# A change to a kernel

A Trainium2 kernel in raw Bass. Each change is traced through the code before it is run; then its result is given, and at the end why.

## The inputs

From the reference program:

~~~python
D_MODEL = 1024
BATCH = 1
SEQ = 128
DEPTH = 2
DEC_BATCH = 1
DEC_SEQ = 256
PAST_LEN = 128
GRID_W = 64
EPS = 1e-6
MLA_HEADS = 16
Q_RANK = 384
KV_RANK = 128
NOPE_DIM = 64
ROPE_DIM = 32
V_DIM = 64
ROPE_THETA = 10000.0
Q_BLOCK = 128
SSD_HEADS = 16
SSD_HEAD_DIM = 64
SSD_INNER = SSD_HEADS * SSD_HEAD_DIM
SSD_GROUPS = 2
SSD_STATE = 128
SSD_CONV_W = 5
SSD_CHUNK = 128
SSD_XBC = SSD_INNER + 2 * SSD_GROUPS * SSD_STATE
CONV_CH = 1024
CONV_W = 31
PEER_HEADS = 8
PEER_DQ = 256
N_KEYS = 128
N_EXPERTS = N_KEYS * N_KEYS
PEER_TOPK = 16
PEER_BLOCK = 128
N_BRANCH = 3
OFF_CQ = 0
OFF_CKV = OFF_CQ + Q_RANK
OFF_KR = OFF_CKV + KV_RANK
OFF_Z = OFF_KR + ROPE_DIM
OFF_XBC = OFF_Z + SSD_INNER
OFF_DT = OFF_XBC + SSD_XBC
OFF_GLU = OFF_DT + 2 * SSD_HEADS
N_IN = OFF_GLU + 2 * CONV_CH
kernel_name = "hybrid_mla_ssd_conv_peer_diffusion_step"
~~~

The reference program's inputs, by name, type and shape:

~~~text
x_prompt: float32 [1, 128, 1024]
x_sample: float32 [1, 256, 1024]
c: float32 [1, 1024]
cache_ckv: float32 [1, 2, 128, 128]
cache_krope: float32 [1, 2, 128, 32]
state_ssd_fwd: float32 [1, 2, 16, 64, 128]
state_ssd_bwd: float32 [1, 2, 16, 64, 128]
c_ctx: float32 [1024]
w_mod: float32 [2, 1024, 6144]
b_mod: float32 [2, 6144]
g_norm1: float32 [2, 1024]
g_norm2: float32 [2, 1024]
w_in: float32 [2, 1024, 5184]
w_gate: float32 [2, 1024, 3072]
b_gate: float32 [2, 3072]
g_q_norm: float32 [2, 384]
w_uq: float32 [2, 384, 1536]
g_kv_norm: float32 [2, 128]
w_ukv: float32 [2, 128, 2048]
w_attn_out: float32 [2, 1024, 1024]
ssd_conv_w: float32 [2, 5, 1536]
ssd_conv_b: float32 [2, 1536]
ssd_dt_bias: float32 [2, 2, 16]
ssd_a_log: float32 [2, 2, 16]
ssd_d: float32 [2, 16]
g_ssd_norm: float32 [2, 1024]
w_ssd_out: float32 [2, 1024, 1024]
cv_dw_w: float32 [2, 31, 1024]
cv_dw_b: float32 [2, 1024]
cv_ln_g: float32 [2, 1024]
cv_ln_b: float32 [2, 1024]
w_cv_pw2: float32 [2, 1024, 1024]
w_out: float32 [2, 1024, 1024]
w_peer_q: float32 [2, 1024, 2048]
peer_keys: float32 [2, 2, 128, 128]
peer_u: float32 [2, 16384, 1024]
peer_v: float32 [2, 16384, 1024]
g_final: float32 [1024]
~~~

## The kernel

This version passes the check below. Parts that the changes do not touch are left out, as marked.

~~~python
import math
from contextlib import ExitStack
import numpy as np
import concourse.bass as bass
from concourse import mybir
ALU = mybir.AluOpType
ACT = mybir.ActivationFunctionType
AX = mybir.AxisListType
F32 = mybir.dt.float32
U32 = mybir.dt.uint32
P = 128
D = 1024
KD = D // P
DEPTH = 2
T = 3
TOK = T * P
EPS = 1e-6
HEADS, NOPE, ROPE, VD = 16, 64, 32, 64
QK = NOPE + ROPE
# ... lines 20 to 25 left out
PH, TOPK, NKEYS = 8, 16, 128
SLOTS = PH * TOPK
# ... lines 28 to 35 left out
V_GQ, V_CW, V_CB, V_UW, V_UB, V_LG, V_LB, V_GS, V_BG = 0, 3, 63, 75, 323, 331, 339, 347, 355
# ... lines 37 to 40 left out
C_ID, C_TF, C_TB, C_ONE, C_RC, C_RS, C_IOTA, C_EPS = 0, 128, 256, 384, 512, 576, 640, 656
N_CONST = 658
BANKS = 8
class Groups:
    def __init__(self):
        self.names, self.by, self.banks, self.before = [], [], [], []
        self.rotation, self.turn, self.held = list(range(BANKS)), 0, {}
    def rotate(self, banks):
        self.rotation, self.turn = list(banks), 0
    def add(self, name, by):
        b = self.rotation[self.turn % len(self.rotation)]
        self.turn += 1
        self.names.append(name)
        self.by.append(by)
        self.banks.append(b)
        self.before.append(self.held.get(b))
# ... lines 57 to 59 left out
    def close(self):
        self.index = {n: i for i, n in enumerate(self.names)}
        assert len(self.index) == len(self.names)
        count = {}
        self.nth = []
        for by in self.by:
            count[by] = count.get(by, 0) + 1
            self.nth.append(count[by])
    def bank(self, name):
        return self.banks[self.number(name)]
# ... lines 70 to 77 left out
def first_norm_order():
    tiles = [(t, c) for t in range(T) for c in range(2)]
    for n in range(FIRST - 1):
        yield "mod", n
    for i in tiles[:5]:
        yield "n1", i
    yield "mod", FIRST - 1
    yield "n1", tiles[5]
SSD_UNITS = [(0, 0), (0, 1), (1, 0), (2, 1), (2, 0), (1, 1)]
def attention_order():
    for i in range(HEADS + 3):
        if i < HEADS:
            yield "K", i
            yield "QT", i
        if 0 <= i - 1 < HEADS:
            yield "SA", i - 1
            yield "SB", i - 1
        if 0 <= i - 2 < HEADS:
            yield "PA", i - 2
            yield "PB", i - 2
        if 0 <= i - 3 < HEADS:
            yield "PV", i - 3
def ssd_order():
    units = [(t, d, g) for t, d in SSD_UNITS for g in range(SG)]
    for i in range(len(units) + 1):
        if i < len(units):
            yield "AB0", units[i]
            yield "AB1", units[i]
        if i in LATE_UNITS:
            yield "MOD", LATE_SSD[1 + LATE_UNITS.index(i)]
        if i >= 1:
            u = units[i - 1]
            yield "YD", u
            if u[0] > 0:
                yield "YO", u
            if state_of(u):
                yield "CS", u
# ... lines 115 to 119 left out
def plan():
    G = Groups()
    chunks, last = [], {}
    def use(chunk, group):
        if chunk not in last:
            chunks.append(chunk)
        last[chunk] = group
# ... lines 127 to 129 left out
    for what, i in first_norm_order():
        if what == "mod":
# ... lines 132 to 169 left out
    for step, h in attention_order():
# ... lines 171 to 184 left out
    for step, u in ssd_order():
# ... lines 186 to 220 left out
    for step, t, i in expert_order():
# ... lines 222 to 224 left out
        if step == "PERM":
            G.add(("perm", t, i), "dve")
        if step == "SPREAD":
            for c in range(2):
                G.add(("spread", t, i, c), "act")
        if step == "SCORES":
            G.add(("ps", t, i), "act")
    G.close()
    return G, chunks, last, acc
# ... lines 234 to 244 stand in the diff
    for n, (r, q, a) in enumerate(gather_order(t)):
        if at.get(a) is None or quads[at[a]] != (r, a):
            at[a] = len(quads)
            quads.append((r, a))
            first.append(n)
            last.append(n)
        last[at[a]] = n
    return quads, first, last
def spread_of(t):
    quads, first, last = spreads(t)
    out = []
    for n, (r, q, a) in enumerate(gather_order(t)):
        out.append(max(u for u in range(len(quads)) if quads[u] == (r, a) and first[u] <= n))
    return out
PARTS = [(0, 0), (0, 1), (1, None), (2, None)]
PART_PIECES = 10
QUERIES_FIRST, QUERIES = 4, (4, 3, 2, 2, 1)
ROW_OF = [0, 1, 2, 3, 4, 5, 0, 1, 2, 3, 4, 5, 0, 1, 6, 7, 2, 3, 4, 5]
while len(ROW_OF) < T * SLOTS:
    ROW_OF += [8, 9, 0, 1, 6, 7, 2, 3, 4, 5]
ROW_OF = ROW_OF[:T * SLOTS]
def use_before(own):
    return max((n for n in range(own) if ROW_OF[n] == ROW_OF[own]), default=None)
def expert_order():
# ... lines 269 to 285 stand in the diff
            for u in range(len(quads)):
                if first[u] // BATCH == b + 1:
                    yield "SPREAD", t, u
# ... lines 289 to 296 stand in the diff
class Sems:
    def __init__(self, nc, names):
        self.all = {n: nc.alloc_semaphore(n) for n in names}
    def __getitem__(self, name):
        return self.all[name]
    def span(self):
        ids = [s.num for s in self.all.values()]
        assert max(ids) - min(ids) + 1 == len(ids)
        return range(min(ids), max(ids) + 1)
# ... lines 306 to 312 left out
class Kernel:
    def __init__(self, nc, io):
        self.nc, self.io = nc, io
        self.G, self.chunks, self.last, self.acc_before = plan()
        self.C = nc.alloc_sbuf_tensor("consts", [P, N_CONST], F32)
# ... lines 318 to 320 left out
        self.vec = nc.alloc_sbuf_tensor("vec", [P, N_VEC], F32)
# ... lines 322 to 335 left out
        self.S = Sems(nc, NAMES + [f"weights_landed{i}" for i in range(RING)])
    def at(self, off, *shape):
        n = int(np.prod(shape))
        assert off + n <= self.pool_n, (off, shape)
        v = self.arena[:, self.ring0 + off:self.ring0 + off + n]
        if len(shape) == 2:
            v = v.rearrange("p (a b) -> p a b", a=shape[0])
        if len(shape) == 3:
            v = v.rearrange("p (a b c) -> p a b c", a=shape[0], b=shape[1])
        return v
# ... lines 346 to 349 left out
    def place(self, chunk):
        n = self.chunks.index(chunk)
        return (n % RING if n < len(self.chunks) - 1 else RING) * CHUNK
    def weights(self, chunk, k, n):
        s = self.place(chunk)
        return self.arena[:, s:s + k * n].rearrange("p (k n) -> p k n", k=k)
    def load_weights(self, sp, l, upto):
        io = self.io
        while self.loaded < min(upto, len(self.chunks)):
            n = self.loaded
            kind, i = self.chunks[n]
            if n >= RING and n < len(self.chunks) - 1:
                sp.wait_ge(self.S["psum_full"], self.G.number(self.last[self.chunks[n - RING]]) + 1)
# ... lines 363 to 365 left out
            s = self.place(self.chunks[n])
            src = src[bass.ds(l, 1), i].rearrange("a p n -> p (a n)")
# ... lines 368 to 376 left out
    def bank(self, name):
        return self.ps[self.G.bank(name)]
    def wait_bank(self, pe, name):
        assert self.G.names[self.pe_at] == name, (self.G.names[self.pe_at], name)
        self.pe_at += 1
        old = self.G.reused(name)
        if old is not None:
            self.wait_taken(pe, old)
# ... lines 385 to 390 left out
        ins.then_inc(self.S["psum_full"], 1)
    def took(self, ins, name):
        by, n = self.G.taken(name)
        self.takes[by] += 1
        assert self.takes[by] == n, (name, self.takes[by], n)
        ins.then_inc(self.S[by + "_took"], 1)
NAMES = ["perm_in", "masks","psum_full", "act_took", "dve_took", "norm_took", "dve_step", "act_step", "pool_step", "loads", "loads2",
         "loads3", "stores", "mod_scaled", "mod_stored", "stats_sq", "stats_var", "stats_sqrt", "h_ready",
# ... lines 399 to 405 stand in the diff
    nc, S, io = K.nc, K.S, K.io
    rows = K.at(0, FIRST * 512)
    brow = K.at(2048, FIRST * 512)
    grow = K.at(4096, D)
    sq = K.at(5120, D)
    mcol = K.at(6144, 2 * KD, 2)
    steps = Steps(S["dve_step"])
    K.dve_steps = steps
    with nc.Block() as block:
        @block.sync
        def _(sp):
            sp.dma_start(K.cT.rearrange("p a b -> p (a b)"), io["c_rows"]).then_inc(S["ctx_loads"], 16)
            K.load_weights(sp, l, 2)
            sp.dma_start(brow[0:2, :], io["mod_rows"][bass.ds(l, 1), 0:FIRST * 512].to_broadcast([2, FIRST * 512])).then_inc(S["loads"], 16)
            sp.dma_start(grow[0:2, :], io["mod_rows"][bass.ds(l, 1), 6 * D:7 * D].to_broadcast([2, D])).then_inc(S["loads"], 16)
            K.load_weights(sp, l, FIRST)
            sp.dma_start(K.vec[:, :], io["vecs"][bass.ds(l, 1)].rearrange("a p n -> p (a n)")).then_inc(S["loads2"], 16)
            sp.dma_start(K.row[:, :], io["rows"][bass.ds(l, 1), :].to_broadcast([P, N_ROW])).then_inc(S["loads2"], 16)
            K.load_weights(sp, l, FIRST + 3)
        @block.scalar
        def _(act):
# ... lines 427 to 430 left out
            for t in range(T):
                name = ("n1", t, 0)
                K.wait_full(act, name)
                for k in range(4):
                    ins = nc.scalar.activation(K.hT[:, k, t * P:(t + 1) * P], K.bank(name)[:, k * P:(k + 1) * P], ACT.Identity,
                                               scale=mcol[:, KD + k, min(t, 1):min(t, 1) + 1], bias=mcol[:, k, min(t, 1):min(t, 1) + 1])
                K.took(ins, name)
        @block.tensor
        def _(pe):
            pe.wait_ge(S["silu_c"], 1)
            for what, i in first_norm_order():
                if what == "mod":
# ... lines 443 to 458 left out
        def _(dve):
# ... lines 460 to 463 left out
            for n in range(FIRST):
# ... lines 465 to 471 left out
                dve.wait_ge(S["dve_step"], k)
# ... lines 473 to 495 left out
class LateModulation:
    def __init__(self, K, r, bias, gain):
        self.K, self.r, self.bias, self.gain = K, r, bias, gain
# ... lines 499 to 501 left out
    def load_bias(self, sp, l, n):
        K = self.K
# ... lines 504 to 506 left out
        sp.dma_start(self.bias, rows[bass.ds(l, 1), n * 512:(n + 1) * 512].to_broadcast([2, 512])).then_inc(K.S["bias_landed"], 16)
        if self.scales(n):
            g = 7 * D + (n - 8) * 512
            sp.dma_start(self.gain, rows[bass.ds(l, 1), g:g + 512].to_broadcast([2, 512])).then_inc(K.S["bias_landed"], 16)
    def store(self, sp, n):
        K = self.K
# ... lines 513 to 515 left out
        K = self.K
# ... lines 517 to 524 left out
        K = self.K
        K.wait_taken(pool, ("mod", n))
        pool.wait_ge(K.S["bias_landed"], 16 * sum(1 + self.scales(i) for i in range(FIRST, n + 1)))
        ins = K.nc.gpsimd.tensor_tensor(self.r, self.r, self.bias, ALU.add)
# ... lines 529 to 533 left out
def spread(io, v):
    t = io["mod_scratch"]
    return bass.AP(tensor=t.tensor, offset=v * D, ap=[[0, P], [6 * D, 2], [1, D]])
def norm_act_stats(K, act, sq, which, before=0):
    nc, S = K.nc, K.S
# ... lines 539 to 546 left out
def norm_stats_dve(K, dve, which, before=0):
    nc, S = K.nc, K.S
# ... lines 549 to 553 left out
    dve.wait_ge(S["dve_step"], K.dve_steps(nc.vector.reciprocal(r, r)))
def norm_apply_dve(K, dve, mrow, srow, tiles):
    nc, S = K.nc, K.S
    for t in tiles:
# ... lines 558 to 560 left out
        dve.wait_ge(S["dve_step"], n)
        nc.vector.tensor_tensor(K.h2(t), K.h2(t), srow[:, c, :], ALU.add).then_inc(S["h_ready"], 1)
def norm2_act_take(K, act, tiles):
    for t in tiles:
        for c in range(2):
            name = ("n2", t, c)
            K.wait_full(act, name)
            K.took(K.nc.scalar.copy(K.hT[:, 4 * c:4 * c + 4, t * P:(t + 1) * P],
# ... lines 569 to 584 left out
def taps(K, dve, dst, src, wcol, bcol, width, length, m, done, ms):
    nc, S = K.nc, K.S
    before = {}
    for k in range(width):
        for j in ms:
            o, i = dst[:, j, :], src[:, j % m, k:k + length]
            w = K.vec[:, wcol + width * j + k:wcol + width * j + k + 1]
            if k:
                dve.wait_ge(S["dve_step"], before[j])
# ... lines 594 to 600 left out
            else:
                ins.then_inc(S[done], 1)
            yield
def project_in(K, l):
    nc, S, io = K.nc, K.S, K.io
# ... lines 606 to 609 left out
    steps = K.dve_steps
    with nc.Block() as block:
# ... lines 612 to 615 left out
        def _(pool):
            for a, b in ((0, 2), (2 + P, 4 + P), (XIN - 2, XIN)):
                nc.gpsimd.memset(xin[:, :, a:b], 0.0)
            for a, b in ((0, 15), (15 + P, 30 + P), (UIN - 15, UIN)):
                last = nc.gpsimd.memset(uin[:, :, a:b], 0.0)
            last.then_inc(S["pads"], 1)
# ... lines 622 to 654 left out
        def _(act):
# ... lines 656 to 666 left out
            act.wait_ge(S["pads"], 1)
# ... lines 668 to 688 left out
        def _(dve):
            dve.wait_ge(S["pads"], 1)
# ... lines 691 to 703 left out
def attention(K, l):
    nc, S, io = K.nc, K.S, K.io
# ... lines 706 to 718 left out
    tmp = K.at(off + 10880 + T * QK, HEADS * ROPE)
    mx = K.at(off + 15488, 2, 4)
    sm = K.at(off + 15496, 2, 4)
    steps = K.dve_steps
# ... lines 723 to 725 left out
    with nc.Block() as block:
# ... lines 727 to 731 left out
        def _(sp):
            late.load_bias(sp, l, LATE_ATTENTION[0])
            sp.dma_start(ckvT[:, P:2 * P], io["cache_kvT"][bass.ds(l, 1)].rearrange("a p n -> p (a n)")).then_inc(S["ctx_loads"], 16)
            sp.dma_start(krT[NOPE:QK, P:2 * P], io["cache_krT"][bass.ds(l, 1)].rearrange("a p n -> p (a n)")).then_inc(S["ctx_loads"], 16)
            sp.dma_start(io["new_krope"][bass.ds(l, 1)].rearrange("a p n -> p (a n)"), krdt[:, 0, 0:ROPE]).then_inc(S["stores"], 16)
            sp.wait_ge(S["kv_ready"], 3)
            sp.dma_start(io["new_ckv"][bass.ds(l, 1)].rearrange("a p n -> p (a n)"), cqkv[:, 0, Q_RANK:512]).then_inc(S["stores"], 16)
# ... lines 739 to 882 left out
        def _(dve):
# ... lines 884 to 887 left out
            dve.wait_ge(S["dve_step"], steps(nc.vector.reciprocal(st[:, 16:22], st[:, 16:22])))
# ... lines 889 to 895 left out
            def rope(src, dst, scratch, heads, t, last=None):
                C = K.C[:, C_RC + 32 * (t - 1):C_RC + 32 * t].rearrange("p (a b n) -> p a b n", a=2, b=2)
                Z = K.C[:, C_RS + 32 * (t - 1):C_RS + 32 * t].rearrange("p (a b n) -> p a b n", a=2, b=2)
# ... lines 899 to 905 left out
                dve.wait_ge(S["dve_step"], n)
                n = steps(nc.vector.tensor_tensor(dst, src, cc, ALU.mult))
                dve.wait_ge(S["dve_step"], n)
                ins = nc.vector.tensor_tensor(dst, dst, scratch, ALU.add)
                if last:
                    ins.then_inc(S[last], 1)
# ... lines 912 to 937 left out
            for step, h in attention_order():
# ... lines 939 to 944 left out
                if step == "SB":
# ... lines 946 to 952 left out
                    dve.wait_ge(S["dve_step"], n)
# ... lines 954 to 960 left out
                if step == "PV":
                    K.wait_taken(dve, ("SB", h))
                    n = steps(nc.vector.reciprocal(sm[:, h % 2, 0:3], sm[:, h % 2, 0:3]))
                    dve.wait_ge(S["dve_step"], n)
# ... lines 965 to 970 left out
def ssd(K, l):
    nc, S, io = K.nc, K.S, K.io
# ... lines 973 to 984 left out
    tmp = K.at(off + 14080, 512)
# ... lines 986 to 990 left out
    steps = K.dve_steps
# ... lines 992 to 1001 left out
    with nc.Block() as block:
        @block.gpsimd
        def _(pool):
            late.finish(pool, LATE_SSD[0])
            n_xw = skips = 0
            for step, u in ssd_order():
# ... lines 1008 to 1031 left out
                if step == "AB1" and skips <= t:
                    for j in range(skips, t + 1):
                        nc.gpsimd.tensor_tensor(
                            y[:, j, :].rearrange("p (h n) -> p h n", h=SH), xs[:, j, :].rearrange("p (h n) -> p h n", h=SH),
                            K.row[:, R_D:R_D + SH].unsqueeze(2).to_broadcast([P, SH, SP_]), ALU.mult).then_inc(S["skip_ready"], 1)
                    skips = t + 1
        @block.sync
        def _(sp):
# ... lines 1040 to 1044 left out
            sp.dma_start(H, io["h0T"][bass.ds(l, 1)].rearrange("a p n -> p (a n)").rearrange("p (d n) -> p d n", d=2)).then_inc(S["ctx_loads"], 16)
# ... lines 1046 to 1055 left out
        def _(act):
            act.wait_ge(S["dt_abs"], 1)
            nc.scalar.activation(ab, ab, ACT.Exp, scale=-1.0).then_inc(S["act_step"], 1)
# ... lines 1059 to 1149 left out
        def _(dve):
# ... lines 1151 to 1153 left out
            dve.wait_ge(S["dve_step"], n)
            nc.vector.scalar_tensor_tensor(out=ab, in0=raw, scalar=-1.0, in1=raw, op0=ALU.mult, op1=ALU.max).then_inc(S["dt_abs"], 1)
            n = steps(nc.vector.tensor_scalar(dt, raw, 0.0, None, ALU.max))
            dve.wait_ge(S["dve_step"], n)
            dve.wait_ge(S["dt_ln"], 1)
            n = steps(nc.vector.tensor_tensor(dt, dt, ab, ALU.add))
            dve.wait_ge(S["dve_step"], n)
# ... lines 1161 to 1183 left out
            for step, u in ssd_order():
# ... lines 1185 to 1212 left out
                if step == "YD":
                    dve.wait_ge(S["skip_ready"], t + 1)
                    if (t, g) in y_last:
                        dve.wait_ge(S["dve_step"], y_last[(t, g)])
# ... lines 1217 to 1224 left out
                if step == "CS":
# ... lines 1226 to 1231 left out
                    else:
# ... lines 1233 to 1237 left out
                        dve.wait_ge(S["dve_step"], n)
                        K.took(nc.vector.tensor_tensor(Hs, Hs, b[:, :], ALU.add), name)
def branches(K, l):
    nc, S, io = K.nc, K.S, K.io
# ... lines 1242 to 1251 left out
    tmp = K.at(off + 3072, 2, 512)
# ... lines 1253 to 1256 left out
    steps = K.dve_steps
# ... lines 1258 to 1260 left out
    with nc.Block() as block:
# ... lines 1262 to 1268 left out
        def _(sp):
# ... lines 1270 to 1278 left out
            for v, dst in zip((4, 3), norm2_rows(K)):
# ... lines 1280 to 1282 left out
        def _(act):
            for k in range(KD):
                K.wait_full(act, ("oT", k))
                K.took(nc.scalar.copy(oT[:, k, :], K.bank(("oT", k))[:, 0:TOK]), ("oT", k))
# ... lines 1287 to 1292 left out
            for i, (br, h, m) in enumerate(BRANCH_ORDER):
# ... lines 1294 to 1296 left out
                for k in range(KD) if (br, h, m) == (1, 0, 0) else ():
                    K.wait_full(act, ("yT", k))
                    K.took(nc.scalar.activation(yT[:, k, :], K.bank(("yT", k))[:, 0:TOK], ACT.Copy,
                                                scale=K.vec[:, V_GS + k:V_GS + k + 1]), ("yT", k))
# ... lines 1301 to 1313 left out
                if LN_AFTER.get((br, h, m)) == "var":
                    K.wait_full(act, ("var", 0))
                    K.took(nc.scalar.activation(std, K.bank(("var", 0))[:, 0:UOUT], ACT.Sqrt, scale=1.0 / D, bias=K.eps), ("var", 0))
                    act.wait_ge(S["ln_ready"], 1)
                    for k in range(KD):
                        for a, e, b0 in ((0, P, 0), (P + 15, UOUT, P)):
                            ins = nc.scalar.activation(uT[:, k, b0:b0 + e - a], uc[:, k, a:e], ACT.Silu,
                                                       scale=K.vec[:, V_LG + k:V_LG + k + 1], bias=K.vec[:, V_LB + k:V_LB + k + 1])
# ... lines 1322 to 1330 left out
        def _(pe):
# ... lines 1332 to 1338 left out
            for br, h, m in BRANCH_ORDER:
# ... lines 1340 to 1345 left out
                for what, name, src in (("g", ("gate", br, h, m), K.hT), ("o", ("br", br, h, m), srcs[br])):
                    chunk = ("big", W_BR + 4 * br + 2 * h + (what == "o"))
                    w = K.weights(chunk, KD, 512)
                    K.wait_weights(pe, chunk)
                    if what == "o" and h == 0 and m == 0:
# ... lines 1351 to 1384 left out
        def _(dve):
            def convolution():
                for m in range(0, KD, 2):
                    yield from taps(K, dve, uc, uin, V_UW, V_UB, CW, UOUT, KD, "u_conv_done", (m, m + 1))
            conv = convolution()
            per_block = -(-CW * KD // (BRANCH_ORDER.index((1, 1, 0)) + 1))
            for i, (br, h, m) in enumerate(BRANCH_ORDER):
# ... lines 1392 to 1394 left out
                if i == 4:
                    dve.wait_ge(S["stats_sqrt"], 2)
                    dve.wait_ge(S["dve_step"], steps(nc.vector.reciprocal(st[:, 27:30], st[:, 27:30])))
# ... lines 1398 to 1408 left out
                else:
# ... lines 1410 to 1412 left out
                    K.took(nc.vector.tensor_tensor(tmp[:, i % 2, 0:TOK], b, gs[:, i % 2, :], ALU.mult), name)
# ... lines 1414 to 1416 left out
                    nc.vector.tensor_tensor(mo, mo, tmp[:, i % 2, 0:TOK], ALU.add).then_inc(S["merged"], 1)
                if (br, h, m) in LN_AFTER:
                    K.wait_taken(dve, (LN_AFTER[br, h, m], 0))
                    if LN_AFTER[br, h, m] == "mu":
                        nc.vector.tensor_tensor(uc, uc, mean.unsqueeze(1).to_broadcast([P, KD, UOUT]), ALU.subtract)\
                            .then_inc(S["uc_ready"], 1)
                    else:
                        dve.wait_ge(S["dve_step"], steps(nc.vector.reciprocal(std, std)))
                        dve.wait_ge(S["squares"], KD)
                        nc.vector.tensor_tensor(uc, uc, std.unsqueeze(1).to_broadcast([P, KD, UOUT]), ALU.mult)\
                            .then_inc(S["ln_ready"], 1)
            dve.wait_ge(S["loads3"], 16)
            for t in range(T):
                for h in range(2):
# ... lines 1431 to 1436 left out
                    K.took(nc.vector.tensor_tensor(tmp[:, i % 2, :], K.bank(("out", h, t))[:, :], gt[:, min(t, 1), h * 512:(h + 1) * 512],
# ... lines 1438 to 1440 left out
                    nc.vector.tensor_tensor(xv, xv, tmp[:, i % 2, :], ALU.add).then_inc(S["x_added"], 1)
# ... lines 1442 to 1445 left out
                dve.wait_ge(S["dve_step"], steps(nc.vector.reciprocal(st[:, 35 + t:36 + t], st[:, 35 + t:36 + t])))
# ... lines 1447 to 1452 left out
def experts(K, l):
    nc, S, io = K.nc, K.S, K.io
    o = B_ROUTE
    ei = K.at(o, 2, SLOTS).bitcast(U32)
    Z = K.at(o + 256, 2, BATCH, 60)
    g2 = K.at(o + 768, 2, D)
    qT = K.at(o + 2816, 16, TOK)
    keys = K.at(o + 8960, 2, P)
    s = K.at(o + 9216, 16 * NKEYS)
# ... lines 1462 to 1468 stand in the diff
    x1 = K.at(o2 + 256, 16, TOPK).bitcast(U32)
    f1 = K.at(o2 + 512, 16, TOPK)
    v2 = K.at(o2 + 768, PH, TOPK)
    x2 = K.at(o2 + 896, PH, TOPK).bitcast(U32)
    hi, lo = K.at(o2 + 1024, SLOTS).bitcast(U32), K.at(o2 + 1152, SLOTS).bitcast(U32)
    hf, lf = K.at(o2 + 1280, SLOTS), K.at(o2 + 1408, SLOTS)
    e1, e2 = K.at(o2 + 1536, SLOTS), K.at(o2 + 1664, SLOTS)
    ex, sm = K.at(o2 + 1792, PH, TOPK), K.at(o2 + 1920, PH)
    o3 = 26624
    gpm = K.at(o3, 2, SLOTS, 4)
    dots = K.at(o3 + 1024, 2, BATCH)
    gel = K.at(o3 + 1032, 2, BATCH)
    masks = K.at(o3 + 1040, 4)
    spare = [K.at(o + 11264, 2 * D), K.at(K.pool_n - 2 * D, 2 * D)]
    def row(k):
        if k < 2:
            return spare[k]
        a = K.place(("big", W_PQ + k // 2 - 1)) + k % 2 * 2 * D
        return K.arena[:, a:a + 2 * D]
    def landed(eng, t, n):
        own = t * SLOTS + n
        k = ROW_OF[own]
        eng.wait_ge(K.gathered[k], 16 * (l * ROW_OF.count(k) + ROW_OF[:own + 1].count(k)))
    steps = K.dve_steps
    with nc.Block() as block:
        @block.sync
        def _(sp):
            K.load_weights(sp, l, len(K.chunks))
            sp.dma_start(keys, io["keysT"][bass.ds(l, 1)].rearrange("a p n -> p (a n)").rearrange("p (d n) -> p d n", d=2)).then_inc(S["key_loads"], 16)
            sp.dma_start(g2, spread(io, 5)).then_inc(S["key_loads"], 16)
        @block.gpsimd
        def _(pool):
            pool.wait_ge(S["key_loads"], 32)
            nc.gpsimd.memset(Z.rearrange("p a b c -> p (a b c)"), 0.0).then_inc(S["masks"], 1)
# ... lines 1503 to 1506 left out
            for t in range(T):
                for n in range(SLOTS):
                    if n == 0 or (t, n) == (0, SLOTS // 2):
                        pool.wait_ge(S["routed"], 1 + PARTS.index((t, (1 if n else 0) if t == 0 else None)))
                    own = t * SLOTS + n
                    k = ROW_OF[own]
                    old = use_before(own)
                    if k >= 2 and old is None:
                        K.wait_full(pool, ("pq", 4 * (k // 2 - 1) + 3))
# ... lines 1516 to 1522 stand in the diff
            def take_scores(t, c):
                K.wait_full(act, ("ps", t, c))
                K.took(nc.scalar.copy(s[:, c * 512:(c + 1) * 512], K.bank(("ps", t, c))[:, :]), ("ps", t, c))
            for c in range(4):
                K.wait_full(act, ("pq0", c))
                K.took(nc.scalar.copy(qT[:, 4 * c:4 * c + 4, 0:P],
                                      K.bank(("pq0", c))[:, :].rearrange("p (k n) -> p k n", k=4)), ("pq0", c))
                if c:
                    take_scores(0, c - 1)
            norm2_act_take(K, act, (1, 2))
            take_scores(0, 3)
            for step, t, i in expert_order():
                b = i
                if step == "PQ":
                    K.wait_full(act, ("pq", i))
                    K.took(nc.scalar.copy(qT[:, i, P:TOK], K.bank(("pq", i))[:, 0:2 * P]), ("pq", i))
                if step in ("ROUTE", "GATES"):
                    act.wait_ge(S["soft_in"], 2 * t + (2 if i is None else i + 1))
                    some = ex if i is None else ex[:, 4 * i:4 * i + 4, :]
# ... lines 1542 to 1547 stand in the diff
                    u = i
                    n_use = sum(len(spreads(x)[0]) for x in range(t)) + u
                    if n_use == 0:
                        act.wait_ge(S["h_ready"], 6)
                    if n_use >= NH:
                        act.wait_ge(S["dot_done"], use_last(n_use - NH) + 1)
                    for c in range(2):
                        name = ("spread", t, u, c)
                        K.wait_full(act, name)
                        K.took(nc.scalar.copy(spread_h[:, n_use % NH, c * 512:(c + 1) * 512], K.bank(name)[:, :]), name)
                if step == "SUM":
                    j = t * NB + b
                    act.wait_ge(S["dot_done"], BATCH * (j + 1))
                    if j >= 2:
                        act.wait_ge(S["z_ready"], j - 1)
                    nc.scalar.activation(gel[:, j % 2, :], dots[:, j % 2, :], ACT.Gelu).then_inc(S["gelu_done"], 1)
        @block.tensor
        def _(pe):
            def scores(t, cs):
                for c in cs:
                    K.wait_bank(pe, ("ps", t, c))
# ... lines 1569 to 1592 left out
            for step, t, i in expert_order():
# ... lines 1594 to 1607 left out
                if step == "PERM":
# ... lines 1609 to 1618 left out
                if step == "SPREAD":
                    r, a = spreads(t)[0][i]
                    tok = 32 * a + 4 * r
                    for c in range(2):
                        name = ("spread", t, i, c)
                        K.wait_bank(pe, name)
                        for g in range(4):
                            mm = nc.tensor.matmul(K.bank(name)[32 * g:32 * g + 32, :], K.ident[:, tok + g:tok + g + 1].to_broadcast([P, 32]),
                                                  K.h2(t)[:, c * 512:(c + 1) * 512], start=True, stop=True)
                        K.full(mm)
                if step == "SUM":
                    j = t * NB + i
                    if i == 0:
                        if t == 0:
                            for old in K.acc_before:
                                K.wait_taken(pe, old)
                        else:
                            pe.wait_ge(S["acc_taken"], t)
                    pe.wait_ge(S["z_ready"], j + 1)
                    for c in range(2):
                        for a in range(BATCH):
                            n = BATCH * i + a
                            r = gather_order(t)[n][0]
                            rw = row(ROW_OF[t * SLOTS + n])
                            mm = nc.tensor.matmul(K.ps[ACC[c]][32 * a:32 * a + 32, :], Z[:, j % 2, a, 28 - 4 * r:60 - 4 * r],
                                                  rw[:, D + c * 512:D + (c + 1) * 512], start=i == 0, stop=i == NB - 1)
                    mm.then_inc(S["v_done"], 1)
        @block.vector
        def _(dve):
            norm_apply_dve(K, dve, mrow, srow, (1, 2))
            dve.wait_ge(S["h_ready"], 6)
            def top16(src, vals, idx, ms):
                for m in ms:
                    k = steps(nc.vector.max(out=vals[:, m, 0:8], in_=src[:, m, :]))
                dve.wait_ge(S["dve_step"], k)
                yield
                for m in ms:
                    k = steps(nc.vector.max_index(idx[:, m, 0:8], vals[:, m, 0:8], src[:, m, :]))
                dve.wait_ge(S["dve_step"], k)
                yield
# ... lines 1659 to 1661 left out
                dve.wait_ge(S["dve_step"], k)
                yield
                for m in ms:
                    k = steps(nc.vector.max(out=vals[:, m, 8:16], in_=src[:, m, :]))
                dve.wait_ge(S["dve_step"], k)
                yield
                for m in ms:
                    k = steps(nc.vector.max_index(idx[:, m, 8:16], vals[:, m, 8:16], src[:, m, :]))
                dve.wait_ge(S["dve_step"], k)
            def chosen(places, ids, out, heads):
                n = len(heads) * TOPK
                a = heads[0] * TOPK
                iota = K.C[:, C_IOTA:C_IOTA + TOPK].unsqueeze(1).to_broadcast([P, n, TOPK])
                some = hot[:, a:a + n, :]
                k = steps(nc.vector.tensor_tensor(some, places[:, a:a + n].unsqueeze(2).to_broadcast([P, n, TOPK]), iota,
                                                  ALU.is_equal))
                dve.wait_ge(S["dve_step"], k)
                for h in heads:
                    hv = hot[:, h * TOPK:(h + 1) * TOPK, :]
                    k = steps(nc.vector.tensor_tensor(hv, hv, ids[:, 2 * h, :].unsqueeze(1).to_broadcast([P, TOPK, TOPK]), ALU.mult))
                dve.wait_ge(S["dve_step"], k)
                dve.wait_ge(S["dve_step"], steps(nc.vector.tensor_reduce(out[:, a:a + n], some, AX.X, ALU.add)))
            def route(t, parts):
                sv = s.rearrange("p (m n) -> p m n", m=16)
                for part in parts:
                    K.wait_taken(dve, ("ps", t, 2 * part + 1))
                    ms = slice(8 * part, 8 * part + 8)
                    yield from top16(sv, v1, x1, range(8 * part, 8 * part + 8))
                    dve.wait_ge(S["dve_step"], steps(nc.vector.tensor_copy(f1[:, ms, :], x1[:, ms, :])))
                    yield
# ... lines 1692 to 1694 left out
                    for h in heads:
                        k = steps(nc.vector.tensor_tensor(
                            cand[:, h, :].rearrange("p (a b) -> p a b", a=TOPK),
                            v1[:, 2 * h, :].unsqueeze(2).to_broadcast([P, TOPK, TOPK]),
                            v1[:, 2 * h + 1, :].unsqueeze(1).to_broadcast([P, TOPK, TOPK]), ALU.add))
                    dve.wait_ge(S["dve_step"], k)
                    for n, _ in enumerate(top16(cand, v2, x2, heads)):
                        if n % 2:
                            yield
                    nc.vector.tensor_tensor(ex[:, hs, :], v2[:, hs, :], v2[:, hs, 0:1].to_broadcast([P, len(heads), TOPK]),
                                            ALU.subtract).then_inc(S["soft_in"], 1)
# ... lines 1706 to 1708 left out
                    dve.wait_ge(S["dve_step"], k)
                    steps(nc.vector.tensor_copy(hf[:, a:e], hi[:, a:e]))
                    k = steps(nc.vector.tensor_copy(lf[:, a:e], lo[:, a:e]))
                    dve.wait_ge(S["dve_step"], k)
                    yield
# ... lines 1714 to 1717 left out
                    dve.wait_ge(S["dve_step"], k)
                    k = steps(nc.vector.tensor_scalar(e1[:, a:e], e1[:, a:e], K.row[:, R_BASE:R_BASE + 1], None, ALU.add))
                    dve.wait_ge(S["dve_step"], k)
                    yield
            def gates(t, part):
                dve.wait_ge(S["soft_exp"], 1 + PARTS.index((t, part)))
# ... lines 1724 to 1726 left out
                dve.wait_ge(S["dve_step"], k)
                k = steps(nc.vector.reciprocal(sm[:, hs], sm[:, hs]))
                dve.wait_ge(S["dve_step"], k)
                nc.vector.tensor_tensor(ex[:, hs, :], ex[:, hs, :], sm[:, hs].unsqueeze(2).to_broadcast([P, n, TOPK]),
                                        ALU.mult).then_inc(S["perm_in"], 1)
            def permuted(t, part):
# ... lines 1733 to 1739 left out
                dst = ei[:, t % 2, n:n + w].rearrange("p (r q a) -> p r q a", r=8, a=4)
                for r in range(8):
                    k = steps(nc.vector.tensor_copy(dst[:, r], src[0][:, r]))
                dve.wait_ge(S["dve_step"], k)
                dve.sem_inc(S["routed"], 1)
                dst = gpm[:, t % 2, n:n + w, :].rearrange("p (r q a) m -> p r q a m", r=8, a=4)
                for r in range(8):
                    for q in range(e - a):
                        ins = nc.vector.tensor_tensor(dst[:, r, q], src[1][:, r, q].unsqueeze(2).to_broadcast([P, 4, 4]),
                                                      masks.unsqueeze(1).to_broadcast([P, 4, 4]), ALU.mult)
# ... lines 1750 to 1754 left out
            for step, t, i in expert_order():
                if step == "ROUTE":
                    for _ in route(t, (0,)):
                        pass
                    gates(t, i)
                if step == "GATES":
                    for _ in pieces:
                        assert False
                    gates(t, i)
                    pieces = None
                if step == "PIECE":
# ... lines 1766 to 1772 stand in the diff
                        n = BATCH * i + a
# ... lines 1774 to 1779 stand in the diff
                            dve.wait_ge(S["gelu_done"], j - 1)
                        U_rows = row(ROW_OF[t * SLOTS + n])[:, 0:D]
                        nc.vector.tensor_tensor_reduce(out=U_rows, in0=U_rows, in1=spread_h[:, n_use % NH, :], scale=1.0, scalar=0.0,
                                                       op0=ALU.mult, op1=ALU.add, accum_out=dots[:, j % 2, a:a + 1]).then_inc(S["dot_done"], 1)
                if step == "SUM":
                    j = t * NB + i
                    dve.wait_ge(S["gelu_done"], j + 1)
                    if j >= 2:
# ... lines 1788 to 1795 stand in the diff
                        cs = slice(c * 512, (c + 1) * 512)
                        ins = nc.vector.tensor_tensor(tmp[:, cs], K.ps[ACC[c]][:, :], g2[:, min(t, 1), cs], ALU.mult)
                        if c:
                            ins.then_inc(S["acc_taken"], 1)
                        else:
# ... lines 1801 to 1808 stand in the diff
        if n < len(last):
            return t * SLOTS + last[n]
        n -= len(last)
def trunk_kernel(nc, io):
    K = Kernel(nc, io)
    S = K.S
    with nc.Block() as block:
        @block.sync
        def _(sp):
            sp.dma_start(K.x[:, :, :], io["x"].rearrange("(t p) n -> p t n", p=P)).then_inc(S["loads"], 16)
            sp.dma_start(K.C[:, :], io["consts"]).then_inc(S["loads"], 16)
            sp.wait_ge(S["loads"], 32)
    nc.all_engine_barrier(sems_to_clear=S.span())
    for l in range(DEPTH):
        K.loaded, K.pe_at, K.takes = 0, 0, {"act": 0, "dve": 0, "norm": 0}
# ... lines 1824 to 1829 left out
        assert K.loaded == len(K.chunks) and K.pe_at == len(K.G.names)
        nc.all_engine_barrier(sems_to_clear=S.span())
    final_norm(K)
def final_norm(K):
    nc, S, io = K.nc, K.S, K.io
# ... lines 1835 to 1837 left out
    K.dve_steps = Steps(S["dve_step"])
    with nc.Block() as block:
        @block.sync
        def _(sp):
            sp.dma_start(gf, io["g_final"].to_broadcast([P, D])).then_inc(S["loads"], 16)
# ... lines 1843 to 1856 left out
def kernel(**a):
# ... lines 1858 to 1861 left out
    def big(w, cols):
        w = w[:, :, cols]
# ... lines 1864 to 1876 left out
    w_big = np.concatenate(parts, axis=1)
    small = np.concatenate([w_in[:, :, OKR:OZ], w_in[:, :, ODT:OG]], axis=2)
# ... lines 1879 to 1881 left out
    def cols(v):
# ... lines 1883 to 1885 left out
    vecs = np.concatenate([cols(a["g_q_norm"]), taps(a["ssd_conv_w"], XC), cols(a["ssd_conv_b"]), taps(a["cv_dw_w"], KD),
                           cols(a["cv_dw_b"]), cols(a["cv_ln_g"]), cols(a["cv_ln_b"]), cols(a["g_ssd_norm"]),
                           cols(a["b_gate"])], axis=2)
    base = (np.arange(L) * NKEYS * NKEYS).astype(np.float32)[:, None]
    rows = np.concatenate([a["g_kv_norm"], a["ssd_dt_bias"].reshape(L, 32), a["ssd_a_log"].reshape(L, 32), a["ssd_d"], base], axis=1)
# ... lines 1891 to 1908 left out
    h0 = np.stack([a["state_ssd_fwd"][0], a["state_ssd_bwd"][0]], axis=1)
    arrays = {
        "x": np.concatenate([a["x_prompt"][0], a["x_sample"][0]], axis=0),
        "c_rows": np.stack([a["c_ctx"].reshape(KD, P), a["c"][0].reshape(KD, P)], axis=2).transpose(1, 0, 2).reshape(P, KD * 2),
        "w_big": w_big, "w_small": w_small, "w_uq": w_uq, "w_ukv": w_ukv,
        "mod_rows": np.concatenate([a["b_mod"], a["g_norm1"], a["g_norm2"]], axis=1),
# ... lines 1915 to 1918 left out
        "experts": np.concatenate([a["peer_u"], a["peer_v"]], axis=2).reshape(L * NKEYS * NKEYS, 2 * D),
# ... lines 1920 to 1936 left out
~~~

## The check

Each version is built for the chip and then run in the instruction-level simulator with its race detector on. The run must end, and the outputs must be finite and agree with the reference within bounds. A version can fail by a data race, a semaphore race, a deadlock, NaN or inf, wrong values, a read of memory that it has not written, or a refusal by the build. The simulator fills memory that was never written with NaN and refuses most reads of bytes that still belong to an earlier tile.

## Change 1, to the kernel above

~~~diff
--- before.py
+++ after.py
@@ -234,11 +234,17 @@
 ACC = (6, 7)
 BATCH = 4
 NB = SLOTS // BATCH
-NH = 5
+NH = 6
 ROWS = 10
 def gather_order(t):
-    halves = [(0, 1), (2, 3)] if t == 0 else [(0, 1, 2, 3)]
-    return [(r, q, a) for qs in halves for r in range(8) for q in qs for a in range(4)]
+    out = []
+    for qs in [(0, 1), (2, 3)] if t == 0 else [(0, 1, 2, 3)]:
+        turn = [(r, q) for r in range(8) for q in qs]
+        out += [(*turn[(b + a) % len(turn)], a) for b in range(len(turn)) for a in range(4)]
+    return out
+def column(t, n):
+    r, q, a = gather_order(t)[n]
+    return 64 * (q // 2) + 8 * r + 4 * (q % 2) + a if t == 0 else 16 * r + 4 * q + a
 def spreads(t):
     quads, first, last = [], [], []
     at = {}
@@ -269,17 +275,19 @@
     for m in range(QUERIES_FIRST):
         yield "PQ", None, m
     yield "ROUTE", 0, 0
+    for u in range(4):
+        yield "SPREAD", 0, u
     yield "PERM", 0, 0
+    yield "PLACE", 0, 0
     m = QUERIES_FIRST
     for t in range(T):
         quads, first, last = spreads(t)
-        for u in range(len(quads)):
-            if first[u] < BATCH:
-                yield "SPREAD", t, u
-        todo = [("PIECE", 0, 1)] * PART_PIECES + [("GATES", 0, 1), ("PERM", 0, 1)] if t == 0 else []
+        assert [u for u in range(len(quads)) if first[u] < BATCH] == [0, 1, 2, 3]
+        placing = ["GATES", "PERM", "REST", "PLACE"]
+        todo = [("PIECE", 0, 1)] * PART_PIECES + [(what, 0, 1) for what in placing] if t == 0 else []
         if t < T - 1:
             todo += [("SCORES", t + 1, c) for c in range(4)]
-            todo += [("PIECE", t + 1, None)] * (2 * PART_PIECES) + [("GATES", t + 1, None), ("PERM", t + 1, None)]
+            todo += [("PIECE", t + 1, None)] * (2 * PART_PIECES) + [(what, t + 1, None) for what in placing]
         total, done = len(todo), 0
         for b in range(NB):
             yield "DOTS", t, b
@@ -289,8 +297,12 @@
             for _ in range(QUERIES[b] if t == 0 and b < len(QUERIES) else 0):
                 yield "PQ", None, m
                 m += 1
+            for u in range(2) if b == NB - 1 and t < T - 1 else ():
+                yield "SPREAD", t + 1, u
             yield "SUM", t, b
-            while done < total and done < total * (b + 1) / (NB - 3):
+            for u in range(2, 4) if b == NB - 1 and t < T - 1 else ():
+                yield "SPREAD", t + 1, u
+            while done < total and done < total * (b + 1) / (NB - 4):
                 yield todo[done]
                 done += 1
         yield "OUT", t, None
@@ -399,7 +411,7 @@
          "x_conv_done", "x_silu", "u_conv_done", "cq_ready", "kv_ready", "kr_ready", "q_roped", "rope_rows",
          "max_ready", "dt_abs", "dt_ln", "cum_ready", "exps_ready", "exp_seg", "m_ready", "xdt_ready", "xw_ready",
          "y_ready", "yn_ready", "uc_ready", "sq_ready", "ln_std", "ln_ready", "uT_ready", "merged", "x_added",
-         "soft_in", "soft_exp", "routed", "dot_done", "gelu_done", "z_ready", "v_done", "spread_ready", "acc_taken", "pads",
+         "soft_in", "soft_exp", "x_out", "routed", "dot_done", "gelu_done", "z_ready", "v_done", "spread_ready", "acc_taken", "pads",
          "ctx_loads", "silu_c", "skip_ready", "last_weights_landed", "norm_rows", "mod_done",
          "bias_landed", "mod_biased", "lat_var", "dta_ready", "key_loads", "gates_ready", "squares"]
 def modulate_and_norm(K, l):
@@ -1462,7 +1474,7 @@
     cand = K.at(o + 9216, PH, 256)
     hot = K.at(o + 9216, SLOTS, TOPK)
     spread_h = K.at(o + 13312, NH, D)
-    tmp = K.at(o + 18432, D)
+    tmp = K.at(o + 9216, D)
     mrow, srow = norm2_rows(K)
     o2 = o + 19456
     v1 = K.at(o2, 16, TOPK)
@@ -1516,7 +1528,7 @@
                     if old is not None:
                         pool.wait_ge(S["v_done"], old // BATCH + 1)
                     nc.gpsimd.indirect_dma_start(row(k), None, io["experts"],
-                                                 bass.IndirectOffsetOnAxis(ap=ei[:, t % 2, n:n + 1], axis=0))\
+                                                 bass.IndirectOffsetOnAxis(ap=ei[:, t % 2, column(t, n):column(t, n) + 1], axis=0))\
                         .then_inc(K.gathered[k], 16)
         @block.scalar
         def _(act):
@@ -1542,6 +1554,8 @@
                     nc.scalar.activation(some, some, ACT.Exp).then_inc(S["soft_exp"], 1)
                 if step == "SCORES":
                     act.wait_ge(S["routed"], 1 + t)
+                    if t > 1:
+                        act.wait_ge(S["x_out"], t - 1)
                     take_scores(t, i)
                 if step == "SPREAD":
                     quads, first, last = spreads(t)
@@ -1766,7 +1780,7 @@
                     if pieces is None:
                         pieces = route(t, (1,) if t == 0 else (0, 1))
                     next(pieces, None)
-                if step == "PERM":
+                if step == "PLACE":
                     permuted(t, i)
                 if step == "DOTS":
                     for a in range(BATCH):
@@ -1774,6 +1788,7 @@
                         j = t * NB + i
                         u = spread_of(t)[n]
                         n_use = sum(len(spreads(x)[0]) for x in range(t)) + u
+                        assert n_use < NH or use_last(n_use - NH) < t * SLOTS + n
                         landed(dve, t, n)
                         K.wait_taken(dve, ("spread", t, u, 1))
                         if j >= 2 and a == 0:
@@ -1788,8 +1803,15 @@
                         dve.wait_ge(S["v_done"], j - 1)
                     else:
                         dve.wait_ge(S["masks"], 1)
-                    nc.vector.tensor_tensor(Z[:, j % 2, :, 28:32], gel[:, j % 2, :].unsqueeze(2).to_broadcast([P, BATCH, 4]),
-                                            gpm[:, t % 2, BATCH * i:BATCH * i + BATCH, :], ALU.mult).then_inc(S["z_ready"], 1)
+                    cols = [column(t, BATCH * i + a) for a in range(BATCH)]
+                    cuts = [0] + [a for a in range(1, BATCH) if cols[a] != cols[a - 1] + 5] + [BATCH]
+                    for a, z in zip(cuts, cuts[1:]):
+                        ins = nc.vector.tensor_tensor(
+                            Z[:, j % 2, a:z, 28:32], gel[:, j % 2, a:z].unsqueeze(2).to_broadcast([P, z - a, 4]),
+                            gpm[:, t % 2, cols[a]:cols[z - 1] + 1:5, :], ALU.mult)
+                        if z < BATCH:
+                            steps(ins)
+                    ins.then_inc(S["z_ready"], 1)
                 if step == "OUT":
                     dve.wait_ge(S["v_done"], (t + 1) * NB)
                     for c in range(2):
@@ -1801,8 +1823,8 @@
                             k = steps(ins)
                     dve.wait_ge(S["dve_step"], k)
                     dve.wait_ge(S["acc_taken"], t + 1)
-                    k = steps(nc.vector.tensor_tensor(K.x[:, t, :], K.x[:, t, :], tmp, ALU.add))
-                    dve.wait_ge(S["dve_step"], k)
+                    nc.vector.tensor_tensor(K.x[:, t, :], K.x[:, t, :], tmp, ALU.add).then_inc(S["x_out"], 1)
+                    dve.wait_ge(S["x_out"], t + 1)
 def use_last(n):
     for t in range(T):
         last = spreads(t)[2]
~~~

### Trace

1. The hunks, in the diff's order.
 - `NH` goes 5 to 6; `gather_order` becomes a staggered walk; `column(t, n)` is new.
 - `expert_order`: tile 0's four spreads move ahead of `PERM`; `PLACE` and `REST` are new steps; a later tile's first four spreads move around `SUM` of the last batch; the todo divisor becomes `NB - 4`.
 - `NAMES` gains `x_out`.
 - `tmp` moves from `o + 18432` to `o + 9216`.
 - The gather takes its index from `ei` column `column(t, n)`.
 - ACT `SCORES` waits on `x_out` for t > 1.
 - DVE runs `permuted` at `PLACE`; an assertion on `use_last` appears in `DOTS`.
 - The `Z` write in `SUM` is split into runs, with a step of 5 over `gpm`.
 - `OUT` increments and waits `x_out` in place of `dve_step`.

2. Space for `spread_h`. It begins at 13312 and takes 6 * 1024 = 6144 words, so it ends at 19456, which is `o2`. It swallows exactly the old `tmp`. No overlap with `v1`.

3. New `tmp`, words 9216..10239, overlaps `s`, `cand` and `hot`. Could live scores be overwritten? At `OUT` of t, every todo item of that tile has been yielded, since the bound reaches `total` at b = 27. `route(t+1)` is therefore finished on DVE, and its last read of `hot` is followed by a `dve_step` wait in `chosen`. The next ACT writes to `s` are `SCORES` for tile 2, behind `act.wait_ge(S["x_out"], t - 1)`, which is 1: tile 0's final add, the last reader of `tmp`, carries that increment. Scores for tile 1 come before any `OUT`. Closed. `x_out` has one incrementing engine, and DVE's own wait for t+1 takes the place of the old step wait.

4. Gather order and columns. For t = 0 a half has 16 turns, and batch b takes turn (b + a) mod 16 for a = 0..3. For t ≥ 1 there are 32 turns. `column` is 4 * turn + a (plus 64 for the second half of t = 0). Successive a add 5, except at a wrap.
 - Batch 0 of t = 1: columns 0, 5, 10, 15, one run, slice 0:16:5, four entries.
 - Batch 31: turns 31, 0, 1, 2 give 124, 1, 6, 11, so cuts are 0, 1, 4; slices 124:125:5 and 1:12:5 have one and three entries.
 The shapes match `gel[:, j % 2, a:z]`. The pieces write disjoint parts of `Z`. The last carries `z_ready`, and it is queued behind the earlier one on DVE.

5. Do `PERM` and `PLACE` sit too far apart for the banks? With t = 0 there are 14 + 28 = 42 todo items over 28 batches. The first `PERM` (item 11) follows `SUM` 7; `REST` and `PLACE` follow `SUM` 8. Between them stand two spreads, four groups. Tile 1's `PERM` follows `SUM` 26 and `PLACE` follows `SUM` 27, again with four groups between. In tile 1 the rate is one item per batch and one spread per batch, so also four groups. The rotation for this phase is left out, but with `ACC = (6, 7)` excluded six banks would cover it. `REST` matches no printed handler, so it only spaces the others.

6. Spread quads of t = 0. Batch 0 makes u0 (0,0), u1 (0,1), u2 (1,2), u3 (1,3), so the assertion on `[0, 1, 2, 3]` holds. Batch 1 adds u4 (a = 1), u5 (a = 3); batch 2 adds u6 (a = 0), u7 (a = 2). u6 reuses the slot of u0, last used in batch 1 (n = 4). u7 reuses that of u1, last used in batch 0. In the middle, u10 of batch 4 reuses u4, last used in batch 2. The half holds 34 quads with its wraps. The second half adds 32, because a = 1 and a = 3 keep their quads across the boundary. Total 66.

7. Transition to t = 1. Its u0 and u1 have `n_use` 66 and 67, reusing 60 and 61, which were made in batch 29 and last used in batch 30. They are yielded after `DOTS` 31. u2 and u3 reuse 62 and 63, last used in batch 31, and are yielded after `SUM` 31. Both close.

8. Quads of t = 1, four turns per r. Batch 0: u0..u3 = (0,0), (0,1), (0,2), (0,3). Batch 1: a = 3 moves to r = 1, u4. Batch 2: a = 2 takes turn 4, u5. Batch 3: a = 0 takes turn 3, still (0,0), at n = 12; a = 1 takes turn 4, making u6 = (1,1) at n = 13. So `last[0]` = 12 and `first[6]` = 13. u6 has `n_use` = 72, and 72 - 6 = 66 is u0 of this same tile. Is that slot free when ACT needs it?
 The new assertion holds: `use_last(66)` = 128 + 12 = 140, below 128 + 13 = 141. It compares positions in DVE's dots only, not ACT's place in the order.

9. The order around it. `first[6] // 4` is 3, so `yield "SPREAD", t, u` for u6 is yielded with b = 2: `DOTS` 2, `SPREAD` 6, `SUM` 2, todo, `DOTS` 3.
 - ACT at `SPREAD` 6: `act.wait_ge(S["dot_done"], use_last(n_use - NH) + 1)` asks for 141.
 - Through `DOTS` 2 of tile 1, DVE has given 128 + 12 = 140. The 141st comes from `DOTS` 3, a = 0.
 - DVE reaches `DOTS` 3 only past `SUM` 2, where j = 34 and `dve.wait_ge(S["gelu_done"], j + 1)` asks for 35.
 - `gelu_done` 35 comes from ACT's `Gelu` at `SUM` 2, after `SPREAD` 6 in ACT's program.
 The Trainium skill's tensor-engine page gives ACT and DVE strict FIFO queues, so ACT cannot run the later `Gelu` past the wait. ACT awaits 141 from DVE, and DVE awaits 35 from ACT. Only that one printed ACT instruction raises `gelu_done`. The cycle is closed on every schedule.

10. Other places in t = 1. u7 (batch 4) reuses u1, last used in batch 2: free. u8 (batch 5) reuses u2, last used in batch 1. From u9 on, u made in batch b reuses one last used three batches earlier or sooner. So u6 alone blocks, and t = 2 would repeat it. The old order made a quad's successors only after all four batches of its r, so no such overlap arose there.

11. Weighing. Space, `tmp`, columns, `Z` slices and `x_out` close. The certain fault is ACT's wait for `dot_done` 141 at tile 1, batch 2 of the first layer, against DVE's wait for `gelu_done` 35. The builder's assertions pass at 140 < 141, and nothing printed fails earlier. The forecast is a hang.

Verdict before the run: it deadlocks (chance of passing: 3 in 100).

### Result

The version deadlocked.

~~~text
DeadlockException: Deadlock detected!
simulate(): machine quiescent with 40 timeline(s) still parked — deadlock:
  Core 0: DVE waits for ACT, ACT waits for DVE.
  Core 0: DVE is stuck at I-11665 (EventSemaphore, just before kernel.py:1809): gelu_done (Sem160) is 34 and must be >= 35. ACT I-7325 (Activation, kernel.py:1577) would add 1, but comes 4 instructions after I-7319, where ACT is stuck; 157
~~~

## Trying a fix

Step 9 of the trace already found this fault: DVE's stuck wait, `gelu_done` at 34 needing 35, is its `SUM` 2 at j = 34. ACT's awaited add comes 4 instructions after its own stuck I-7319, which fits the `dot_done` 141 wait. The tail after "157" is cut.

~~~diff
--- before.py
+++ after.py
@@ -292,6 +292,8 @@
         for b in range(NB):
             yield "DOTS", t, b
-            for u in range(len(quads)):
-                if first[u] // BATCH == b + 1:
+            coming = [u for u in range(len(quads)) if first[u] // BATCH == b + 1]
+            held = [u for u in coming if u >= NH and last[u - NH] // BATCH == b + 1]
+            for u in coming:
+                if u not in held:
                     yield "SPREAD", t, u
             for _ in range(QUERIES[b] if t == 0 and b < len(QUERIES) else 0):
@@ -306,4 +308,6 @@
                 yield todo[done]
                 done += 1
+            for u in held:
+                yield "SPREAD", t, u
         yield "OUT", t, None
 class Sems:
~~~

In tiles 1 and 2 only u6 is held back, until after `SUM` 2 and, in tile 1, its todo item. ACT then raises `gelu_done` 35 before it waits for dot 141, DVE gives that dot at `DOTS` 3, a = 0, and only a = 1 needs u6. All engines and `plan` share the order, so group numbers agree. `NH`, the space and the distance from `PERM` to `PLACE` stay. The remaining risk is a fault hidden later, in the wraps or tile 2, or in the left-out bank rotation. Chance of passing: 86 in 100.

The patched version passed the check.

The run confirms that holding u6 back removes the deadlock and that no second fault shows; the patched version was not run on a chip. It cures the fault. Given up: u6's spread ahead of `SUM` 2 in tiles 1 and 2, so ACT's copies no longer precede that `Gelu`. No other slot needs mending. "All engines and `plan` share the order" is false: Pool walks `for n in range(SLOTS)`.

## Why change 1 failed

The deciding rule is program order in the code, with strict FIFO for ACT and DVE from the Trainium skill: a refill that waits on a slot's last use must stand after everything this use needs from the refilling engine. Before the change, a row's four quads ended in one batch and their successors began in the next, so every refill, issued between the two, waited on dots already given. A chip would hang too (not run).

The trace in hindsight. Steps 8 and 9 decided it, and both hold. Step 5 rested on the left-out rotation and step 4 left the split `Z` write partly open; the patched version keeps both, and neither fails the check. Step 10's repeat in tile 2 (`n_use` 107 against 101) recounts correctly, but the failing run never reached it; the patched version holds that spread back too, so no run shows it failing alone.

To carry over. When a change reorders the uses of slots recycled round-robin, compare each slot's last use with the point in the shared program order where the refill is issued, not only with the first use of the new contents.
